# A change to a kernel

A Trainium2 kernel in raw Bass. Each change is traced through the code before it is run; then its result is given, and at the end why.

## The inputs

From the reference program:

~~~python
D_MODEL = 1024
BATCH = 1
SEQ = 256
DEPTH = 1
HG_HEADS = 4
HG_DK = 128
HG_DV = 128
HG_KEY_WIDTH = HG_HEADS * HG_DK
HG_WIDTH = HG_HEADS * HG_DV
HG_CHUNK = 64
MB_HEADS = 8
MB_DH = 64
MB_WIDTH = MB_HEADS * MB_DH
MB_BLOCK = 256
MB_TOPK = 3
MB_QCHUNK = 16
REL_BUCKETS = 32
REL_MAX_DIST = 128
N_GROUPS = 4
EXPERTS_PER_GROUP = 8
N_EXPERTS = N_GROUPS * EXPERTS_PER_GROUP
TOP_K = 2
EXPERT_HIDDEN = 512
MOE_BLOCK = 128
DN_ALPHA = (2.0 * DEPTH) ** 0.25
DN_BETA = (8.0 * DEPTH) ** -0.25
NORM_EPS = 1e-5
IN_SIZES = (HG_KEY_WIDTH, HG_KEY_WIDTH, HG_WIDTH, HG_WIDTH, MB_WIDTH, MB_WIDTH, MB_WIDTH, D_MODEL, D_MODEL)
IN_COLS = sum(IN_SIZES)
DEPTH_2 = 2
N_MIXERS = 4
N_META = 16
Q_BLOCK = 128
EPS = 1e-6
POOL_WINDOWS = (2, 4, 8, 16)
N_POOL_GROUPS = len(POOL_WINDOWS)
POOL_GROUP = D_MODEL // N_POOL_GROUPS
N_HEADS = 16
HEAD_DIM = D_MODEL // N_HEADS
MLA_HEADS = 16
MLA_Q_RANK = 384
MLA_KV_RANK = 256
MLA_NOPE = 64
MLA_ROPE = 32
MLA_V = 64
ROPE_THETA = 10000.0
def setup_inputs(seed=0):
    out = dict(first_inputs(seed))
    for name, value in second_inputs(seed + 1).items():
        if name != "x":
            out[name + "_2"] = value
    return out
def setup_inputs(seed=0):
    import zlib
    import numpy as np
    out = dict(_drawn_inputs(seed))
    spreads = {}
    factors = {'b_in': 3.787,
     'lb_logits': 5.752,
     'hg_norm_g': 3.24,
     'rel_bias': 3.893,
     'b_group': 4.096,
     'b_expert': 7.213,
     'ln2_b': 13.742,
     'norm_mix_2': 3.107,
     'norm_ffn_2': 3.443,
     'pool_scale_2': 3.699,
     'final_norm_2': 8.03}
    for name, (base, spread) in spreads.items():
        noise = np.random.default_rng([zlib.crc32(name.encode()), seed]).standard_normal(out[name].shape)
        drawn = base * np.exp(spread * noise) if base else spread * noise
        out[name] = __import__('jax').numpy.asarray(drawn.astype(out[name].dtype))
    for name, factor in factors.items():
        out[name] = (out[name] * factor).astype(out[name].dtype)
    return out
~~~

## The kernel

This version passes the check below. Parts that the changes do not touch are left out, as marked.

~~~python
import math
import numpy as np
import concourse.bass as bass
from concourse import mybir
F32 = mybir.dt.float32
F32R = mybir.dt.float32r
U32 = mybir.dt.uint32
I32 = mybir.dt.int32
ALU = mybir.AluOpType
ACT = mybir.ActivationFunctionType
AX = mybir.AxisListType.X
D = 1024
S = 256
NMETA = 16
L = S + NMETA
DFF = 2816
ALPHA = 2.0 ** 0.25
CAP = 64
KEEP = 40
NE = 32
OVR = S - KEEP
FAR = 1.0e6
BANDW = 416
POOLW = 4 * BANDW + 8 * L
HIDE = -(2.0 ** 99)
ATILES = ((0, 0, 256, 0), (128, 112, 144, 256), (256, 240, 16, 400))
AW = 416
CM = {}
# ... lines 29 to 33 left out
CMW = _at
PC = {}
# ... lines 36 to 39 left out
PCW = _at
# ... lines 41 to 43 left out
    def put(name, a):
        o, w = CM[name]
        cm[:, o:o + w] = a
# ... lines 47 to 86 left out
class Queue:
    def __init__(self, eng, sem):
        self.eng, self.sem, self.n, self.seen = eng, sem, 0, {}
    def wait(self, *tokens):
        for t in tokens:
            if t is not None and self.seen.get(t[0].name, 0) < t[1]:
                self.seen[t[0].name] = t[1]
                self.eng.wait_ge(t[0], t[1])
    def go(self, f):
        self.n += 1
        f(self.eng).then_inc(self.sem, 1)
        return self.sem, self.n
    def quiet(self, f):
        f(self.eng)
def build(nc, t, out):
    sems = []
    def sem(name):
        s = nc.alloc_semaphore(name)
        sems.append(s)
        return s
    pe, act, dve, pool, sp = (Queue(q, sem(n)) for q, n in (
        (nc.tensor, "s_pe"), (nc.scalar, "s_act"), (nc.vector, "s_dve"), (nc.gpsimd, "s_pool"), (nc.sync, "s_sp")))
    dma_count = {}
    def dma(q, dst, src, s, **kw):
        dma_count[s.name] = dma_count.get(s.name, 0) + 16
        q.quiet(lambda e: e.dma_start(dst, src, **kw).then_inc(s, 16))
        return s, dma_count[s.name]
    base = (nc.sbuf_base + 63) // 64 * 64
    KB = 1024
    def sb(name, cols, at, dt=F32, rows=128):
        return nc.alloc_sbuf_tensor_at(name, [rows, cols], dt, offset=base + at)
    def view(x, off, dims, p0=0, rows=128):
        a = x[:, :]
        w = a.ap[0][0]
        return bass.AP(tensor=a.tensor, offset=p0 * w + off, ap=[[w, rows]] + [list(v) for v in dims])
    PS = nc.alloc_psum_tensor("PS", [128, 4096], F32)
    def bank(b, off, *dims, p0=0, rows=128):
        return view(PS, 512 * b + off, dims, p0, rows)
    free = [None] * 8
    def mm(o, a, b, start, stop, last=False, **kw):
        f = lambda e: e.matmul(o, a, b, start=start, stop=stop, **kw)
        return pe.go(f) if last else pe.quiet(f)
    RN, HN = 6, 3
    raw = [sb(f"raw{i}", 2048, 8 * KB * i) for i in range(RN)]
    hi = [sb(f"hi{i}", 2048, 48 * KB + 8 * KB * i, F32R) for i in range(HN)]
    lo = [sb(f"lo{i}", 2048, 72 * KB + 8 * KB * i, F32R) for i in range(HN)]
# ... lines 133 to 136 left out
    A0 = 105 * KB
    def con(name, off=0, w=None, p0=0, rows=128):
        o, cw = CM[name]
        return view(cm, o + off, [[1, w or cw]], p0, rows)
    def par(name, i=0, w=1):
        return view(pc, PC[name][0] + i, [[1, w]])
    def warm(tok, x, off, n):
        pe.wait(tok, free[7])
        for i in range(n):
            r = mm(bank(7, 0, [1, 256]), view(x, off, [[1, 128]]), view(x, off, [[1, 256]]), True, True, last=(i == n - 1))
        free[7] = r
    units = []
    def tcols(w, rows, c0, n):
        return w[rows[0]:rows[1], c0:c0 + n].rearrange("(c p) n -> p c n", p=128)
    win = t["w_in"]
    for nm in ("f", "q", "i", "mq", "mk", "mv", "g"):
        c0 = {"q": 0, "f": 512, "i": 1024, "g": 1536, "mq": 2048, "mk": 2560, "mv": 3072}[nm]
        for j in range(2):
            units.append((nm, j, tcols(win, (0, D), c0 + 256 * j, 256), 256, 8))
    for nm, c0 in (("ga", 3584), ("gb", 4608)):
        for j in range(4):
            units.append((nm, j, tcols(win, (0, D), c0 + 256 * j, 256), 256, 8))
    for nm in ("w_proj_a", "w_proj_b"):
        for j in range(2):
            units.append((nm, j, tcols(t[nm], (0, 512), 512 * j, 512), 512, 4))
    for j in range(4):
        units.append(("w_out", j, tcols(t["w_out"], (0, D), 256 * j, 256), 256, 8))
    def gu(e):
        for j in range(4):
            units.append(("gu", (e, j), tcols(t["w_gate_up"][e], (256 * j, 256 * j + 256), 0, 1024), 1024, 2))
    def dn(e):
        for j in range(2):
            units.append(("dn", (e, j), tcols(t["w_down"][e], (256 * j, 256 * j + 256), 0, 1024), 1024, 2))
    for e in range(NE):
        gu(e)
# ... lines 172 to 174 left out
    def ffn_units(i):
        for f in range(11):
            units.append(("fg", (i, f), tcols(t["ffn_w_gate"][i], (0, D), 256 * f, 256), 256, 8))
            units.append(("fu", (i, f), tcols(t["ffn_w_up"][i], (0, D), 256 * f, 256), 256, 8))
        for c in range(4):
            for k in range(3):
                n = 8 if k < 2 else 6
                units.append(("fd", (i, c, k), tcols(t["ffn_w_down"][i], (1024 * k, 1024 * k + 128 * n), 256 * c, 256), 256, n))
    units.append(("pw", 0, t["pool_w"].rearrange("g (c p) n -> p (g c) n", p=128), 256, 8))
    ffn_units(0)
    for j in range(4):
        for i in range(3):
            units.append(("qkv", (i, j), tcols(t["sb_w_qkv"], (0, D), 1024 * i + 256 * j, 256), 256, 8))
    for j in range(4):
        units.append(("wo", j, tcols(t["sb_w_o"], (0, 768), 256 * j, 256), 256, 6))
    units.append(("wo", 4, tcols(t["sb_w_o"], (768, 1024), 0, 1024), 1024, 2))
    ffn_units(1)
    NU = len(units)
    s_raw = [sem(f"s_raw{i}") for i in range(RN)]
    loaded, hi_tok, lo_tok, used = {}, {}, {}, {}
    E0 = next(i for i, u in enumerate(units) if u[0] == "gu")
    EN = 5
    rbuf = lambda i: extra[i - E0] if E0 <= i < E0 + EN else raw[(i if i < E0 else i - EN) % RN]
    s_ex = [sem(f"s_ex{i}") for i in range(EN)]
    P0 = next(i for i, u in enumerate(units) if u[0] == "pw")
    s_g = [sem(f"s_g{i}") for i in range(4)]
    extra = {}
    def load(i):
        if i >= NU:
            return
        _, _, src, n, c = units[i]
        if i == P0:
            sp.wait((s_g[3], 16))
        prev = i - RN - EN if E0 + EN <= i < E0 + EN + RN else i - RN
        if prev >= 0:
            sp.wait(hi_tok[prev], lo_tok[prev])
        loaded[i] = dma(sp, view(rbuf(i), 0, [[n, c], [1, n]]), src, s_raw[(i if i < E0 else i - EN) % RN])
    state = {"prepped": 0, "next": 0}
    def prep():
        i = state["prepped"]
        if i >= NU:
            return
        state["prepped"] += 1
        kind, _, _, n, c = units[i]
        r, h, l = (view(x, 0, [[1, n * c]]) for x in (rbuf(i), hi[i % HN], lo[i % HN]))
        hf = view(hi[i % HN], 0, [[1, n * c]]).bitcast(F32)
        act.wait(loaded[i], used.get(i - HN))
        hi_tok[i] = act.go(lambda e: e.copy(h, r))
        q = pool if kind == "dn" and units[i][1][1] == 0 and i < P0 - 4 or i in (E0 + 1, E0 + 2, P0, P0 + 1, P0 + 2) else dve
        q.wait(loaded[i], hi_tok[i], used.get(i - HN))
        lo_tok[i] = q.go(lambda e: e.tensor_tensor(l, r, hf, ALU.subtract))
        if i < E0:
            load(i + RN if i + RN < E0 else i + RN + EN)
        elif i >= E0 + EN:
            load(i + RN)
    class Unit:
        pass
    def take(kind, tag, ahead=2):
        i = state["next"]
        state["next"] += 1
        assert units[i][0] == kind and units[i][1] == tag, (units[i][:2], kind, tag)
        while state["prepped"] <= min(i + ahead, NU - 1 if i >= P0 else P0 - 1):
            prep()
        pe.wait(hi_tok[i], lo_tok[i])
        u = Unit()
        n = units[i][3]
        u.i = i
        u.h = lambda k, c0, w: view(hi[i % HN], n * k + c0, [[1, w]])
        u.l = lambda k, c0, w: view(lo[i % HN], n * k + c0, [[1, w]])
        return u
    def release(u, tok):
        used[u.i] = tok
    def stationary_w(u, o, m, ks, xh, xl, start=True, stop=True, need=None):
        for n, k in enumerate(ks):
            if need is not None:
                pe.wait(*need[k])
            a, b = start and n == 0, stop and n == len(ks) - 1
            mm(o, u.h(n, 128 * m, 128), xh(k), a, False)
            mm(o, u.h(n, 128 * m, 128), xl(k), False, False)
            tok = mm(o, u.l(n, 128 * m, 128), xh(k), False, b, last=(n == len(ks) - 1))
        return tok
    def moving_w(u, o, c0, w, ks, xh, xl, start=True, stop=True):
        for n, k in enumerate(ks):
            a, b = start and n == 0, stop and n == len(ks) - 1
            mm(o, xh(k), u.h(n, c0, w), a, False)
            mm(o, xl(k), u.h(n, c0, w), False, False)
            tok = mm(o, xh(k), u.l(n, c0, w), False, b, last=(n == len(ks) - 1))
        return tok
    at = A0
    def area(name, cols, dt=F32, rows=128):
        nonlocal at
        x = sb(name, cols, at, dt, rows)
        at += 4 * cols
        return x
    XH, XL = area("XH", 2048, F32R), area("XL", 2048, F32R)
    QT, BT, KT, VA, GT = (area(n, 1024) for n in ("QT", "BT", "KT", "VA", "GT"))
    MQ, MK, MV = (area(n, 1024) for n in ("MQ", "MK", "MV"))
    SGA, SGB = area("SGA", 2048), area("SGB", 2048)
    D0, D1 = area("D0", 1024), area("D1", 1024)
    at -= 4096
    SL = area("SL", 1024)
    QE, KE = area("QE", 1024), area("KE", 1024)
    AA0, AA1 = area("AA0", 1024), area("AA1", 512)
    TT = [area(f"TT{i}", 512) for i in range(2)]
    PT = area("PT", 768)
# ... lines 280 to 282 left out
    SCN = sb("SCN", 1024, A0 + 4 * (2048 * 2 + 1024 * 8 + 4096 + 1024))
# ... lines 284 to 287 left out
    d_tab = nc.dram_tensor("d_tab", (8, 384), F32).ap()
    d_o = nc.dram_tensor("d_o", (NE * OVR, D), F32).ap()
    d_y = nc.dram_tensor("d_y", (NE * KEEP, D), F32).ap()
    s_x, s_c, s_p, s_r, s_scn, s_hot, s_xt = (sem(n) for n in ("s_x", "s_c", "s_p", "s_r", "s_scn", "s_hot", "s_xt"))
    s_x1 = sem("s_x1")
    tx = []
    for n in range(2):
        half = lambda x: view(x, 1024 * n, [[1, 1024]])
        tx.append(dma(act if n else sp, half(xraw), t["xT"][:, 1024 * n:1024 * n + 1024], (s_x, s_x1)[n]))
    load(0)
    load(1)
    tp = dma(act, pc[:, :], t["pc"], s_p)
    load(2)
    tscn = dma(act, SCN[:, :], t["scan"], s_scn)
    tr = dma(act, rowp[:, :], t["rows"], s_r)
    dma(act, rbs[:, :], t["rb"], s_hot)
    thot = dma(act, hot[:, :], t["hot"], s_hot)
    load(3)
    tcm = dma(act, cm[:, :], t["cm"], s_c)
    load(4)
    load(5)
    xs_ready = {}
    for n in range(2):
# ... lines 311 to 338 left out
    LB, OLB = 24, 28
# ... lines 340 to 342 left out
    def project_t(nm, j, evac):
        b = nproj[0] % 3
        nproj[0] += 1
        u = take(nm, j)
        pe.wait(free[b])
        for m in range(2):
            tok = stationary_w(u, bank(b, 256 * m, [1, 256]), m, range(8), xh, xl, need=xs_ready)
        release(u, tok)
        free[b] = evac(b, tok)
    def project_n(nm, j, row, evac):
        b = nproj[0] % 3
        nproj[0] += 1
        u = take(nm, j)
        pe.wait(free[b], txh, txl, tr, tcm)
        for i in range(2):
            o = bank(b, 256 * i, [1, 256])
            mm(o, con("ones", p0=0, rows=1), view(rowp, row + 256 * j, [[1, 256]], rows=1), True, False)
            tok = moving_w(u, o, 0, 256, range(8), xht(i), xlt(i), start=False)
        release(u, tok)
        free[b] = evac(b, tok)
    fk = {}
    def evac_f(j):
        def f(b, tok):
            act.wait(tok, tp, nb)
            for m in range(2):
                h = 2 * j + m
                act.go(lambda e: e.activation(view(BT, 256 * h, [[1, 256]]), bank(b, 256 * m, [1, 256]), ACT.Sigmoid, bias=par("b_in", 4 + h)))
                r = act.go(lambda e: e.activation(view(KT, 256 * h, [[1, 256]]), bank(b, 256 * m, [1, 256]), ACT.Sigmoid, bias=sm(32 + h), scale=-1.0))
                dve.wait(r, tlb)
                fk["k", h] = dve.go(lambda e: e.tensor_scalar(view(KT, 256 * h, [[1, 256]]), view(KT, 256 * h, [[1, 256]]), sm(OLB + h), None, ALU.mult))
                fk["f", h] = dve.go(lambda e: e.tensor_scalar(view(BT, 256 * h, [[1, 256]]), view(BT, 256 * h, [[1, 256]]), sm(OLB + h), sm(LB + h), ALU.mult, ALU.add))
            return r
        return f
    def evac_act(dst, bcol, func, key):
        def f(b, tok):
            act.wait(tok, tp)
            for m in range(2):
                r = act.go(lambda e, m=m: e.activation(dst(m), bank(b, 256 * m, [1, 256]), func, bias=par("b_in", bcol + m)))
            fk[key] = r
            return r
        return f
    def evac_tok(dst, key):
        def f(b, tok):
            dve.wait(tok)
            r = dve.go(lambda e: e.tensor_copy(dst, bank(b, 0, [256, 2], [1, 256])))
            fk[key] = r
            return r
        return f
    project_t("f", 0, evac_f(0))
    project_t("f", 1, evac_f(1))
    s_tab = sem("s_tab")
    s_tt = [sem("s_tt0"), sem("s_tt1")]
    pe.wait(thot)
    tk = mm(bank(7, 0, [1, 384], rows=8), rbs[:, :], hot[:, :], True, True, last=True)
# ... lines 397 to 399 left out
    act.wait(tk)
    ttab = dma(act, d_tab, wtab[:, :], s_tab)
    def toeplitz(pair, q):
        return dma(q, view(TT[pair % 2], 0, [[256, 2], [1, 256]]),
                   bass.AP(tensor=d_tab.tensor, offset=768 * pair, ap=[[1, 128], [384, 2], [1, 256]]), s_tt[pair % 2])
    act.wait(fk["f", 3])
# ... lines 406 to 408 left out
    DE = [D0, D1]
    LV = [128, 64, 32, 16, 8, 4, 2, 1, 0]
# ... lines 411 to 441 left out
    def level_m(n):
        m, d = LV[n], DE[n % 2]
        dve.wait(lev.get(("e", n)), fk["q", 1], fk["k", 3], fk["k", 1], lev.get("pe"), tz)
        if m == 128:
            lh = lambda x, o: view(x, o, [[256, 4], [1, 128]])
            dve.go(lambda e: e.tensor_tensor(lh(KE, 0), lh(KT, 0), lh(d, 0), ALU.mult))
            r = dve.go(lambda e: e.tensor_tensor(lh(QE, 128), lh(QT, 128), lh(d, 128), ALU.mult))
        elif m:
            half = lambda x, o: view(x, o, [[2 * m, 512 // m], [1, m]])
            dve.go(lambda e: e.tensor_tensor(half(KE, 0), half(KT, 0), half(d, 0), ALU.mult))
# ... lines 452 to 494 left out
    tt_tok = {0: toeplitz(0, pool), 1: toeplitz(1, pool)}
    for n, f in enumerate(work[1:]):
        if n < len(LV):
            level_m(n)
        f()
        if n < len(LV):
            level_s(n)
        if n + 2 < len(LV):
            level_d(n + 2)
    for h in range(4):
        dve.wait(fk["g", h // 2])
        fk["gn"] = dve.go(lambda e, h=h: e.tensor_scalar(view(GT, 256 * h, [[1, 256]]), view(GT, 256 * h, [[1, 256]]), par("hgn", h), None, ALU.mult))
    def gate(nm, j, c0, dst):
        project_t(nm, j, evac_act(lambda m: view(dst, 256 * (2 * j + m), [[1, 256]]), c0 + 2 * j, ACT.Sigmoid, (nm, j)))
    OT = sb("OT", 1024, A0 + 4 * (2048 * 2 + 1024 * 8 + 4096))
    SQ = QE
    OAH = sb("OAH", 1024, A0 + 4 * (2048 * 2), F32R)
    OAL = sb("OAL", 1024, A0 + 4 * (2048 * 2 + 1024), F32R)
    OBH = sb("OBH", 1024, A0 + 4 * (2048 * 2 + 2048), F32R)
    OBL = sb("OBL", 1024, A0 + 4 * (2048 * 2 + 3072), F32R)
# ... lines 515 to 521 left out
    to = dve.go(lambda e: e.tensor_copy(OT[:, :], bank(5, 0, [1, 1024])))
# ... lines 523 to 549 left out
    pool.wait(toh, tol)
    txt = dma(pool, view(xtok, 0, [[1024, 2], [1, 1024]]), t["x"][0].rearrange("(i p) n -> p i n", p=128), s_xt)
    gate("ga", 2, 28, SGA)
    gate("ga", 3, 28, SGA)
    moba = {"pt": [None, None], "sl": tol}
    def moba_scores(g):
        pe.wait(fk["mq", 0], fk["mq", 1], fk["mk", 0], fk["mk", 1], free[3], free[4])
        for a in range(2):
            p0 = 64 * a
            mq = lambda i: view(MQ, 256 * g + 128 * i, [[1, 128]], p0, 64)
            mm(bank(3 + a, 0, [1, 128]), mq(0), view(MK, 256 * g, [[1, 128]], p0, 64), True, True)
            r = mm(bank(3 + a, 128, [1, 256]), mq(1), view(MK, 256 * g, [[1, 256]], p0, 64), True, True, last=(a == 1))
        x = TT[g % 2]
        dve.wait(r, tt_tok[g], moba["sl"], moba["pt"][0], moba["pt"][1])
        r0 = dve.go(lambda e: e.scalar_tensor_tensor(view(SL, 0, [[384, 2], [1, 128]]), bank(3, 0, [512, 2], [1, 128]), 0.125,
                                                     view(x, 127, [[256, 2], [-1, 128]]), ALU.mult, ALU.add))
        r1 = dve.go(lambda e: e.scalar_tensor_tensor(view(SL, 128, [[384, 2], [1, 256]]), bank(3, 128, [512, 2], [1, 256]), 0.125,
                                                     view(x, 255, [[256, 2], [-1, 256]]), ALU.mult, ALU.add))
        free[3] = free[4] = r1
        if g + 2 < 4:
            pool.wait(r1)
            tt_tok[g + 2] = toeplitz(g + 2, pool)
        dve.wait(r1)
        dve.go(lambda e: e.tensor_reduce(sm(64, 2), view(SL, 0, [[384, 2], [1, 128]]), AX, ALU.max))
        r = dve.go(lambda e: e.tensor_reduce(sm(66, 2), view(SL, 128, [[384, 2], [1, 256]]), AX, ALU.max))
        dve.wait(r)
        r = dve.go(lambda e: e.tensor_scalar(sm(68, 4), sm(64, 4), -1.0, None, ALU.mult))
        act.wait(r)
        for a in range(2):
            for i in range(2):
                s = view(SL, 384 * a + 128 * i, [[1, 128 + 128 * i]])
                r = act.go(lambda e, s=s, c=68 + 2 * i + a, z=72 + 2 * i + a: e.activation(s, s, ACT.Exp, bias=sm(c), accum_out=sm(z)))
        dve.wait(r)
        r = dve.go(lambda e: e.reciprocal(sm(76, 4), sm(72, 4)))
        dve.wait(r)
        for a in range(2):
            for i in range(2):
                s = view(SL, 384 * a + 128 * i, [[1, 128 + 128 * i]])
                r = dve.go(lambda e, s=s, c=76 + 2 * i + a: e.tensor_scalar(s, s, sm(c), None, ALU.mult))
        moba["p"] = r
    def moba_out(g):
        pe.wait(moba["p"], tcm, free[5], free[6], free[7])
        tr_ = []
        for a in range(2):
            for c, s in ((0, 0), (128, 128), (256, 256)):
                r = pe.go(lambda e, c=c, s=s, a=a: e.transpose(bank(5 + a, c, [1, 128]), view(SL, 384 * a + s, [[1, 128]]), con("ident")))
            q = act if a else dve
            q.wait(r, moba.get("pv"))
            f = (lambda e, a=a: e.copy(view(PT, 384 * a, [[1, 384]]), bank(5 + a, 0, [1, 384]))) if a else \
                (lambda e, a=a: e.tensor_copy(view(PT, 384 * a, [[1, 384]]), bank(5 + a, 0, [1, 384])))
            free[5 + a] = q.go(f)
            tr_.append(free[5 + a])
            moba["pt"][a] = r
        pe.wait(*tr_)
        pe.wait(fk["mv", 0], fk["mv", 1])
        for a in range(2):
            h = 2 * g + a
            mm(bank(7, 0, [1, 256], p0=64 * a, rows=64), view(MV, 64 * h, [[1, 64]]), view(PT, 384 * a, [[1, 256]]), True, False)
            r = mm(bank(7, 128, [1, 128], p0=64 * a, rows=64), view(MV, 512 + 64 * h, [[1, 64]]), view(PT, 384 * a + 256, [[1, 128]]), False, True, last=(a == 1))
        moba["pv"] = r
        act.wait(r, tol)
        rh = act.go(lambda e: e.copy(view(OBH, 256 * g, [[1, 256]]), bank(7, 0, [1, 256])))
        dve.wait(rh)
        free[7] = dve.go(lambda e: e.tensor_tensor(view(OBL, 256 * g, [[1, 256]]), bank(7, 0, [1, 256]),
                                                   view(OBH, 256 * g, [[1, 256]]).bitcast(F32), ALU.subtract))
        moba["hl"] = (rh, free[7])
    moba_scores(0)
    for g in range(4):
        gate("gb", g, 36, SGB)
        moba_out(g)
        if g < 3:
            moba_scores(g + 1)
    def load_extra(n, off, *toks):
        extra[n] = sb(f"EX{n}", 2048, A0 + off * KB)
        _, _, src, w, c = units[E0 + n]
        sp.wait(*toks)
        loaded[E0 + n] = dma(sp, view(extra[n], 0, [[w, c], [1, w]]), src, s_ex[n])
    load_extra(0, 40, moba["hl"][1], moba["p"], moba["pv"])
    load_extra(2, 80)
    load_extra(3, 64)
    load_extra(4, 88)
    MXH = sb("MXH", 2048, A0, F32R)
    MXL = sb("MXL", 2048, A0 + 8192, F32R)
    xdone = used[state["next"] - 1]
    mix, mix_need = {}, {}
    for w, src, sg, need in (("w_proj_a", (OAH, OAL), SGA, (toh, tol)), ("w_proj_b", (OBH, OBL), SGB, moba["hl"])):
        for j in range(2):
            b = 0 if j == 0 else 2
            u = take(w, j)
            pe.wait(*need)
            pe.wait(free[b], free[b + 1])
            for m in range(4):
                tok = stationary_w(u, bank(b + m // 2, 256 * (m % 2), [1, 256]), m, range(4),
                                   lambda k: view(src[0], 256 * k, [[1, 256]]), lambda k: view(src[1], 256 * k, [[1, 256]]))
            release(u, tok)
            dve.wait(tok, fk["ga", 3], fk["gb", 3])
            for n in range(2):
                at2 = 1024 * j + 512 * n
                s = view(sg, at2, [[1, 512]])
                r = dve.go(lambda e: e.tensor_tensor(s, bank(b + n, 0, [1, 512]), s, ALU.mult))
                free[b + n] = r
                if w == "w_proj_b":
# ... lines 652 to 666 left out
    LG = sb("LG", 1024, A0 + 56 * KB)
    LBT = sb("LBT", 1024, A0 + 60 * KB)
    s_ln, s_ln2 = sem("s_ln"), sem("s_ln2")
    def bcast_row(q, dst, src, s_ln):
        return dma(q, dst[:, :], bass.AP(tensor=src.tensor, offset=src.offset, ap=[[0, 128], [1, 1024]]), s_ln)
    load_extra(1, 48, *mix_need[3], *mix_need[7])
    WR = sb("WR", 288, A0 + 29 * KB)
    s_wr = sem("s_wr")
    act.wait(*mix_need[7])
    bcast_row(act, LG, t["ln1_g"], s_ln)
    tln = bcast_row(act, LBT, t["ln1_b"], s_ln)
    twr = dma(act, WR[:, :], t["wr"], s_wr)
    wu = {}
    for j, i, ks in ((0, 0, (0, 4)), (0, 1, (0, 4)), (0, 0, (4, 8)), (0, 1, (4, 8)), (1, 0, (0, 8)), (1, 1, (0, 8)),
                     (2, 0, (0, 8)), (3, 0, (0, 8)), (2, 1, (0, 8)), (3, 1, (0, 8))):
        if j not in wu:
            wu[j] = take("w_out", j, ahead=1 if j == 3 else 2)
        b = 4 + 2 * i + j // 2
# ... lines 685 to 701 left out
    RTR = sb("RTR", 1024, A0 + 24 * KB)
    ST = sb("ST", 64, A0 + 28 * KB)
    def layer_norm(i, xin, g, b, tok, tl, reads=None):
        o = view(xin, 1024 * i, [[1, 1024]])
        st = lambda c, w: view(ST, 32 * i + c, [[1, w]])
        dve.wait(tok)
        dve.go(lambda e: e.bn_stats(st(0, 6), view(xin, 1024 * i, [[1, 512]])))
        r = dve.go(lambda e: e.bn_stats(st(6, 6), view(xin, 1024 * i + 512, [[1, 512]])))
        dve.wait(r)
        r = dve.go(lambda e: e.bn_aggr(st(12, 2), st(0, 12)))
        dve.wait(r)
        r = dve.go(lambda e: e.tensor_scalar(st(14, 1), st(13, 1), 1e-5, None, ALU.add))
        dve.wait(r)
        r = dve.go(lambda e: e.reciprocal(st(14, 1), st(14, 1)))
        act.wait(r)
        r = act.go(lambda e: e.activation(st(14, 1), st(14, 1), ACT.Sqrt))
        dve.wait(r)
        r = dve.go(lambda e: e.tensor_scalar(o, o, st(12, 1), st(14, 1), ALU.subtract, ALU.mult))
        dve.wait(r, tl)
        r = dve.go(lambda e: e.tensor_tensor(o, o, g, ALU.mult))
        q = dve if i else pool
        q.wait(r, tl)
        return q.go(lambda e: e.tensor_tensor(o, o, b[:, :], ALU.add))
    x1_tok = []
    for i in range(2):
        dve.wait(mix["o", i], txt)
        r = dve.go(lambda e, i=i: e.scalar_tensor_tensor(view(X1, 1024 * i, [[1, 1024]]), view(xtok, 1024 * i, [[1, 1024]]), ALPHA,
                                                         bank(4 + 2 * i, 0, [1, 1024]), ALU.mult, ALU.add))
        free[4 + 2 * i] = free[5 + 2 * i] = r
        x1_tok.append(layer_norm(i, X1, LG[:, :], LBT, r, tln))
        prep()
    wout_done = used[state["next"] - 1]
    X1T = sb("X1T", 2048, A0 + 32 * KB)
    LT = sb("LT", 256, A0 + 30 * KB + 256, rows=36)
    lt_tok = []
    pe.wait(twr, free[4], tr)
    for i in range(2):
        pe.wait(x1_tok[i])
        pe.wait(free[2 * i], free[2 * i + 1])
        for k in range(8):
            f = lambda e: e.transpose(bank(2 * i, 128 * k, [1, 128]), view(X1, 1024 * i + 128 * k, [[1, 128]]), con("ident"))
            r = pe.go(f) if k == 7 else pe.quiet(f)
        act.wait(r)
        free[2 * i] = free[2 * i + 1] = act.go(lambda e, i=i: e.copy(view(X1T, 128 * i, [[256, 8], [1, 128]]), bank(2 * i, 0, [128, 8], [1, 128])))
        pe.wait(free[2 * i])
        o = bank(4, 128 * i, [1, 128], rows=36)
        mm(o, view(rowp, 1024, [[1, 36]], rows=1), con("ones", rows=1), True, False)
        for k in range(8):
            r = mm(o, view(WR, 36 * k, [[1, 36]]), view(X1T, 256 * k + 128 * i, [[1, 128]]), False, k == 7, last=(k == 7))
        act.wait(r)
        lt_tok.append(act.go(lambda e: e.copy(view(LT, 128 * i, [[1, 128]], rows=36), o)))
        act.wait(wout_done)
        h, l, x = (view(y, 1024 * i, [[1, 1024]]) for y in (X1H, X1L, X1))
# ... lines 755 to 764 left out
    UI = sb("UI", 64, A0 + 28 * KB + 256, U32)
    OV, OD, OVM, MAXC = 680, 684, 688, 692
# ... lines 767 to 810 left out
    GW = 700
# ... lines 812 to 835 left out
    DP = 694
    dve.go(lambda e: e.tensor_scalar(rt(OV, [1, 4]), rt(RA, [1, 4]), float(KEEP), None, ALU.is_ge))
    r = dve.go(lambda e: e.scalar_tensor_tensor(rt(DP, [1, 4]), rt(EF, [1, 4]), float(CAP), rt(RA, [1, 4]), ALU.mult, ALU.add))
    dve.wait(r)
    tdst = dve.go(lambda e: e.scalar_tensor_tensor(rt(DST, [1, 4]), rt(OV, [1, 4]), FAR, rt(DP, [1, 4]), ALU.mult, ALU.add))
    dve.wait(tdst)
    def row_numbers():
        dve.go(lambda e: e.scalar_tensor_tensor(rt(DP, [1, 4]), rt(EF, [1, 4]), float(KEEP), rt(RA, [1, 4]), ALU.mult, ALU.add))
        dve.go(lambda e: e.tensor_scalar(rt(OVM, [1, 4]), rt(RA, [1, 4]), float(KEEP), None, ALU.is_lt))
        r = dve.go(lambda e: e.scalar_tensor_tensor(rt(OD, [1, 4]), rt(EF, [1, 4]), float(OVR), rt(RA, [1, 4]), ALU.mult, ALU.add))
        dve.wait(r)
        dve.go(lambda e: e.tensor_tensor(rt(ROW, [1, 4]), rt(DP, [1, 4]), rt(OVM, [1, 4]), ALU.mult))
        r = dve.go(lambda e: e.scalar_tensor_tensor(rt(OD, [1, 4]), rt(OD, [1, 4]), float(-KEEP), rt(OV, [1, 4]), ALU.add, ALU.mult))
        dve.wait(r)
        dve.go(lambda e: e.tensor_copy(view(UI, 32, [[1, 4]]), rt(ROW, [1, 4])))
        r = dve.go(lambda e: e.tensor_copy(view(UI, 36, [[1, 4]]), rt(OD, [1, 4])))
        dve.wait(r)
        dve.go(lambda e: e.scalar_tensor_tensor(rt(OD, [1, 4]), rt(OVM, [1, 4]), -FAR, rt(OD, [1, 4]), ALU.mult, ALU.add))
        r = dve.go(lambda e: e.tensor_reduce(rt(MAXC, [1, 1]), rt(CNT, [1, 32]), AX, ALU.max))
        dve.wait(r)
        r = dve.go(lambda e: e.tensor_scalar(rt(MAXC, [1, 1]), rt(MAXC, [1, 1]), float(KEEP), None, ALU.is_gt))
        dve.wait(r)
        return dve.go(lambda e: e.tensor_copy(view(flag, 0, [[1, 1]]), rt(MAXC, [1, 1])))
    XS = [sb(f"XS{i}", 4096, A0 + 41 * KB + 16 * KB * i, F32R) for i in range(2)]
    SS = [sb(f"SS{i}", 512, A0 + 73 * KB + 2 * KB * i, F32R) for i in range(2)]
    SF = sb("SF", 512, A0 + 29 * KB)
    DG = sb("DG", 8, A0 + 31 * KB)
    T1 = sb("T1", 1024, A0 + 77 * KB, rows=64)
    G1 = sb("G1", 1024, A0 + 81 * KB, rows=64)
    HM = sb("HM", 512, A0 + 85 * KB, rows=64)
    T2 = sb("T2", 1024, A0 + 87 * KB, rows=64)
    YY = [sb(f"YY{i}", 1024, A0 + 91 * KB + 4 * KB * i, rows=64) for i in range(2)]
    HT = [sb(f"HT{i}", 512, A0 + 32 * KB + 2 * KB * i, F32R) for i in range(2)]
    GB, DB, TB, SB_ = 0, 2, 4, (5, 6)
    xs_tok, xs_free, ss_free = {}, [None, None], [None, None]
    ex = {}
    def select(g):
        x = SS[g % 2]
        q = pool if g else dve
        q.wait(tdst, tcm, ss_free[g % 2], ex.get("dg"))
        r = q.go(lambda e: e.tensor_scalar(view(DG, 0, [[1, 4]]), rt(DST, [1, 4]), float(-256 * g), None, ALU.add))
        q.wait(r, ex.get("sf"))
        for i in range(2):
            rs = q.go(lambda e, i=i: e.tensor_scalar(view(SF, 256 * i, [[1, 256]]), con("iota"), view(DG, 2 * i, [[1, 1]]), None, ALU.is_equal))
            r2 = q.go(lambda e, i=i: e.tensor_scalar(view(x, 256 * i, [[1, 256]]), con("iota"), view(DG, 2 * i + 1, [[1, 1]]), None, ALU.is_equal))
        q.wait(r2)
        ex["dg"] = r2
        r = q.go(lambda e: e.tensor_tensor(x[:, :], x[:, :].bitcast(F32), SF[:, :], ALU.add))
        ex["sf"] = r
        ex["sel", g] = r
    def gather(g, ks):
        for k in ks:
            b = SB_[k % 2]
            pe.wait(ex["sel", g], tx1h, tx1l, free[b])
            for half, x in ((0, X1H), (1, X1L)):
                for i in range(2):
                    r = mm(bank(b, 256 * half, [1, 256]), view(x, 1024 * i + 128 * k, [[1, 128]]), view(SS[g % 2], 256 * i, [[1, 256]]),
                           i == 0, i == 1, last=(half == 1 and i == 1))
            act.wait(r, xs_free[g % 2])
            free[b] = act.go(lambda e, b=b, k=k: e.copy(view(XS[g % 2], 512 * k, [[64, 2], [128, 4], [1, 64]]), bank(b, 0, [256, 2], [64, 4], [1, 64])))
            xs_tok[g, k] = free[b]
            if k == 7:
                ss_free[g % 2] = r
                ex["last_gather"] = r
    def up(e):
        g = e // 4
        for j in range(4):
            u = take("gu", (e, j))
            if j == 0:
                pe.wait(free[GB], free[GB + 1])
            for kk in range(2):
                k = 2 * j + kk
                pe.wait(xs_tok[g, k])
                x = view(XS[g % 2], 512 * k + 128 * (e % 4), [[1, 128]])
                for c in range(2):
                    o = bank(GB + c, 0, [1, 512])
                    mm(o, x, u.h(kk, 512 * c, 512), k == 0, False)
                    tok = mm(o, x, u.l(kk, 512 * c, 512), False, k == 7, last=(kk == 1 and c == 1))
            release(u, tok)
        if e % 4 == 3:
            xs_free[g % 2] = tok
        act.wait(tok, ex.get("g1"))
        ra = act.go(lambda q: q.copy(T1[:, :], bank(GB, 0, [1, 1024], p0=64, rows=64)))
        dve.wait(ra, ex.get("hm"))
        r = dve.go(lambda q: q.tensor_tensor(G1[:, :], bank(GB, 0, [1, 1024], rows=64), T1[:, :], ALU.add))
        free[GB] = free[GB + 1] = ex["g1"] = r
    def gate_hidden(e):
        act.wait(ex["g1"])
        r = act.go(lambda q: q.activation(view(T1, 0, [[1, 512]], rows=64), view(G1, 0, [[1, 512]], rows=64), ACT.Silu))
        dve.wait(r, ex.get("tr"))
        ex["hm"] = ex["g1"] = dve.go(lambda q: q.tensor_tensor(HM[:, :], view(T1, 0, [[1, 512]], rows=64), view(G1, 512, [[1, 512]], rows=64), ALU.mult))
    def turn(e):
        pe.wait(ex["hm"], free[TB])
        for k in range(4):
            f = lambda q, k=k: q.transpose(bank(TB, 64 * k, [1, 64]), view(HM, 128 * k, [[1, 128]], rows=64), con("ident", w=64, rows=64))
            r = pe.go(f) if k == 3 else pe.quiet(f)
        ex["tr"] = r
        x = HT[e % 2]
        act.wait(r, ex.get(("down", e - 2)))
        ra = act.go(lambda q: q.copy(view(x, 0, [[128, 4], [1, 64]]), bank(TB, 0, [64, 4], [1, 64])))
        dve.wait(ra, ex.get(("down", e - 2)))
        rb = dve.go(lambda q: q.tensor_tensor(view(x, 64, [[128, 4], [1, 64]]), bank(TB, 0, [64, 4], [1, 64]), view(x, 0, [[128, 4], [1, 64]]).bitcast(F32), ALU.subtract))
        free[TB] = rb
        ex["ht", e] = (ra, rb)
    s_y = [sem("s_y0"), sem("s_y1")]
    y_tok = {}
    def down(e):
        x = HT[e % 2]
        for j in range(2):
            u = take("dn", (e, j))
            if j == 0:
                pe.wait(free[DB], free[DB + 1], *ex["ht", e])
                if e + 1 < NE:
                    gate_hidden(e + 1)
            for kk in range(2):
                k = 2 * j + kk
                for c in range(2):
                    o = bank(DB + c, 0, [1, 512])
                    s = view(x, 128 * k, [[1, 128]])
                    mm(o, s, u.h(kk, 512 * c, 512), k == 0, False)
                    tok = mm(o, s, u.l(kk, 512 * c, 512), False, k == 3, last=(kk == 1 and c == 1))
            release(u, tok)
        ex["down", e] = tok
        act.wait(tok, ex.get("t2"))
        ex["t2c"] = act.go(lambda q: q.copy(T2[:, :], bank(DB, 0, [1, 1024], p0=64, rows=64)))
    def store(e):
        dve.wait(ex["t2c"], y_tok.get(e - 2))
        y = YY[e % 2]
        r = dve.go(lambda q: q.tensor_tensor(y[:, :], bank(DB, 0, [1, 1024], rows=64), T2[:, :], ALU.add))
        free[DB] = free[DB + 1] = ex["t2"] = r
        pool.wait(r)
        y_tok[e] = dma(pool, d_y[KEEP * e:KEEP * (e + 1), :], view(y, 0, [[1, 1024]], rows=KEEP), s_y[e % 2])
    PM = sb("PM", POOLW, A0 + 41 * KB)
    LROW = sb("LROW", 2048, A0 + 65 * KB, rows=1)
    LB2 = sb("LB2", 1024, A0 + 73 * KB)
    MT = sb("MT", 1024, A0 + 81 * KB, rows=NMETA)
    s_pm, s_mt = sem("s_pm"), sem("s_mt")
    nb_ = 4 * BANDW + 4 * L
    late = (((PM, 0, 128, nb_), t["pool"]), ((PM, nb_, NMETA, 4 * L), t["pool_m"]), ((LROW, 0, 1, 1024), t["ln2_g"]),
            ((LROW, 1024, 1, 1024), t["ln2_b"]), ((MT, 0, NMETA, D), t["meta"]))
    def load_late(start, n, s_):
        (x, off, rows, w), src = late[n]
        if len(src.shape) == 1:
            src = src.rearrange("(o n) -> o n", o=1)
        return start(view(x, off, [[1, w]], rows=rows), src, s_)
    to_act = lambda dst, src, s_: dma(act, dst, src, s_)
    act.wait(*[free[4], rd])
    select(0)
# ... lines 984 to 1007 left out
    store(NE - 1)
    act.wait(ex["g1"])
    tmt = load_late(to_act, 4, s_mt)
    RR = [sb(f"RR{i}", 1024, A0 + 4 * KB * i) for i in range(4)]
    pool.wait(trow, y_tok[NE - 2], y_tok[NE - 1], ex["last_gather"], ex["t2"])
    rr_tok = []
    for n in range(4):
        pool.quiet(lambda e: e.indirect_dma_start(RR[n][:, :], None, d_y, bass.IndirectOffsetOnAxis(ap=view(UI, 32 + n, [[1, 1]]), axis=0)).then_inc(s_g[n], 16))
        rr_tok.append((s_g[n], 16))
    s_ov = [sem(f"s_ov_{n}") for n in ("pe", "act", "dve", "pool", "sp")]
    s_ore = sem("s_ore")
    s_ow, s_oy, s_og = sem("s_ow"), sem("s_oy"), [sem(f"s_og{i}") for i in range(4)]
    before = [(q.sem, q.n) for q in (pe, act, dve, pool)] + rr_tok + [tln2, tpm, tmt]
    engines = (nc.tensor, nc.scalar, nc.vector, nc.gpsimd, nc.sync)
    for q in (pe, act, dve, pool, sp):
        q.wait(trow)
    over = nc.values_load(view(flag, 0, [[1, 1]], rows=1).bitcast(I32), min_val=0, max_val=1)
    with nc.If(over > 0):
# ... lines 1026 to 1028 left out
        GUW = sb("GUW", 8192, A0 + 41 * KB)
        DNW = sb("DNW", 4096, A0 + 85 * KB)
        XG = sb("XG", 8 * OVR, A0 + 32 * KB)
        OS_ = sb("OS_", 2 * OVR, A0 + 73 * KB)
        OT_ = sb("OT_", 512, A0 + 75 * KB)
        OG = sb("OG", 512, A0 + 77 * KB)
        OY = sb("OY", 512, A0 + 29 * KB)
        OX = sb("OX", OVR, A0 + 31 * KB)
        nc.all_engine_barrier()
        with nc.Fori(0, NE) as ei:
            ope, oact, odve, opool, osp = (Queue(q, x) for q, x in zip(engines, s_ov))
            nd = [0]
            def odma(q, dst, src, s_, n):
                q.eng.dma_start(dst, src).then_inc(s_, 16)
                return s_, n
            odma(osp, view(GUW, 0, [[1024, 8], [1, 1024]]), t["w_gate_up"][bass.ds(ei, 1)].rearrange("o (c p) n -> p (o c) n", p=128), s_ow, 16)
# ... lines 1045 to 1053 left out
            def omm(o, a, b, start, stop):
                return ope.go(lambda e: e.matmul(o, a, b, start=start, stop=stop))
# ... lines 1056 to 1099 left out
        odve.wait(r)
        nc.sync.wait_ge(odve.sem, odve.n)
        for n in range(5):
            load_late(lambda dst, src, s_: nc.sync.dma_start(dst, src).then_inc(s_, 16), n, s_ore)
        nc.sync.wait_ge(s_ore, 16 * 5)
        nc.all_engine_barrier()
    AX2 = sb("AX2", 2048, A0 + 57 * KB)
    XRH = sb("XRH", 2048, A0 + 85 * KB, F32R)
    XRL = sb("XRL", 2048, A0 + 93 * KB, F32R)
    MTH = sb("MTH", 1024, A0 + 65 * KB, F32R, rows=NMETA)
    MTL = sb("MTL", 1024, A0 + 77 * KB, F32R, rows=NMETA)
    PMR = sb("PMR", POOLW, A0 + 41 * KB, F32R)
    pmr = lambda off, w, rows=128: view(PMR, off, [[1, w]], rows=rows)
    SCR = sb("SCR", 1024, A0 + 89 * KB, rows=NMETA)
    HH = sb("HH", 8 * L, A0 + 32 * KB)
    HW = 4 * 8 * L
    s_m = sem("s_m")
    act.wait(ex["down", NE - 1])
    tmeta = dma(act, view(HH, 0, [[L, 8], [1, NMETA]]), t["metaT"].rearrange("p (c n) -> p c n", c=8), s_m)
    act.wait(tx1l, xs_free[1])
    tax = act.go(lambda e: e.activation(AX2[:, :], X1[:, :], ACT.Copy, scale=ALPHA))
    act.wait(tpm)
    act.go(lambda e: e.copy(view(PMR, 0, [[1, 4 * BANDW]]), view(PM, 0, [[1, 4 * BANDW]])))
    tpmr = act.go(lambda e: e.copy(view(PMR, nb_, [[1, 4 * L]], rows=NMETA), view(PM, nb_, [[1, 4 * L]], rows=NMETA)))
    def token_rms(key, src, h, l, rows, tok, dead, scratch):
        c = 80 + 2 * key
        s1, s2 = (view(small, c + i, [[1, 1]], rows=rows) for i in range(2))
        act.wait(tok, *dead)
        r = act.go(lambda e: e.activation(scratch, src, ACT.Square, accum_out=s1))
        dve.wait(r)
        r = dve.go(lambda e: e.tensor_scalar(s2, s1, 1.0 / D, 1e-6, ALU.mult, ALU.add))
# ... lines 1131 to 1134 left out
        act.wait(r)
        rh = act.go(lambda e: e.activation(h, src, ACT.Copy, scale=s2))
        dve.wait(rh)
        return rh, dve.go(lambda e: e.scalar_tensor_tensor(l, src, s2, h.bitcast(F32), ALU.mult, ALU.subtract))
    pe.wait(tln2, *free[4:8])
    for n in range(4):
        r = mm(bank(4 + n, 0, [1, 512]), con("ones", rows=1), view(LROW, 512 * n, [[1, 512]], rows=1), True, True, last=True)
    LG2 = bank(4, 0, [1, 1024])
    act.wait(r, ex["last_gather"])
    tln2 = free[6] = free[7] = act.go(lambda e: e.copy(LB2[:, :], bank(6, 0, [1, 1024])))
    dve.wait(tln2)
    mt_tok = token_rms(2, MT[:, :], MTH[:, :], MTL[:, :], NMETA, tmt, (tln2, ex["last_gather"], ex["g1"], ex["t2"], y_tok[NE - 1], y_tok[NE - 2]), SCR[:, :])
    x2_tok, xr_tok = [], {}
    for i in range(2):
# ... lines 1149 to 1160 left out
    AH = sb("AH", 8 * L + 128, A0, F32R)
    AL = sb("AL", 8 * L + 128, A0 + 9 * KB, F32R)
    RS = sb("RS", L, A0 + 18 * KB)
    SQ1 = sb("SQ1", L, A0 + 18 * KB + 1088)
    SQS = sb("SQS", L, A0 + 18 * KB + 2176)
    PF = sb("PF", 8 * L, A0 + 22 * KB)
    AM = sb("AM", 128 + AW, A0 + 22 * KB)
    FH = sb("FH", 22 * L, A0 + 41 * KB, F32R)
    FL = sb("FL", 22 * L, A0 + 41 * KB + 88 * L, F32R)
# ... lines 1170 to 1188 left out
    for k in range(8):
        g = k // 2
        b = (4 + k) % 8
        pe.wait(free[b])
        for n, (h, l, col, off, rows) in enumerate(((XRH, XRL, 0, BANDW * g + 128, 128), (XRH, XRL, 1024, BANDW * g, 128),
                                                    (MTH, MTL, 0, nb_ + L * g, NMETA))):
            for x in (h, l):
# ... lines 1196 to 1212 left out
    class Norm:
        def __init__(self, gname, gi, afree, q0=0, half=True):
            self.g, self.gi, self.afree, self.q0, self.half = gname, gi, afree, q0, half
            self.need = {}
            self.sq = None
# ... lines 1218 to 1236 left out
        def factors(self, b):
            q0 = self.q0
            pe.wait(self.sq, free[b])
            ss["mm"] = r = mm(bank(b, 0, [1, L - q0]), con("ones"), tc(SQS, 0, q0), True, True, last=True)
            dve.wait(r)
            r = dve.go(lambda e: e.tensor_scalar(tc(RS, 0, q0), bank(b, 0, [1, L - q0]), 1.0 / D, 1e-6, ALU.mult, ALU.add))
            free[b] = r
            dve.wait(r)
            r = dve.go(lambda e: e.reciprocal(tc(RS, 0, q0), tc(RS, 0, q0)))
            act.wait(r)
            self.rs = act.go(lambda e: e.activation(tc(RS, 0, q0), tc(RS, 0, q0), ACT.Sqrt))
            return self.rs
        def columns(self, b, tiles, col):
            pe.wait(self.sq, free[b])
            for n, (p0, w) in enumerate(tiles):
                r = mm(bank(b, n, [1, 1], rows=w), view(SQS, p0, [[1, w]]), con("ones", w=1), True, True, last=True)
            ss["mm"] = r
            for n, (p0, w) in enumerate(tiles):
                v = view(small, col + n, [[1, 1]], rows=w)
                dve.wait(r)
# ... lines 1257 to 1284 left out
    def ffn(i, cur, nxt, q0, tiles=None):
        w = L - q0
        fh = {}
        for f in range(11):
            bb = 4 * (f % 2)
            for which, nm in enumerate(("fg", "fu")):
                u = take(nm, (i, f))
                for m in range(2):
# ... lines 1293 to 1296 left out
                if which == 0:
                    gtok = tok
                elif f == 0:
                    cur.factors(7)
            x = F2[f % 2]
# ... lines 1302 to 1304 left out
            flat = view(x, 0, [[1, 2 * w]])
            dve.wait(gtok, cur.rs, fh.get(f - 2))
            r = dve.go(lambda e, xa=xa, bb=bb: e.tensor_tensor(xa, pair(bb), rs, ALU.mult))
            free[bb] = free[bb + 1] = r
# ... lines 1309 to 1338 left out
        return tok
    s_am = sem("s_am")
    act.wait(*pooled[3])
    tam = dma(act, AM[:, :], t["am"], s_am)
    AMR = sb("AMR", 128 + AW, A0 + 22 * KB, F32R)
    amr = lambda off, w: view(AMR, off, [[1, w]])
# ... lines 1345 to 1350 left out
    EE = [sb(f"EE{i}", 2 * AW, A0 + 73 * KB + 8 * AW * i) for i in range(2)]
    PP = [sb(f"PP{i}", 2 * AW, A0 + 73 * KB + 8 * AW * (2 + i)) for i in range(2)]
# ... lines 1353 to 1359 left out
    PB_ = (6, 7)
    def qkv_unit(i, j):
        u = take("qkv", (i, j))
        if i < 2:
# ... lines 1364 to 1368 left out
            def evac():
                dve.wait(tok, cur.rs, pe_f)
                dst = view(Q2, 512 * j, [[S, 2], [1, w]]) if i == 0 else view(K2, 768 * j, [[384, 2], [1, w]])
                r = dve.go(lambda e: e.scalar_tensor_tensor(dst, bank(pb, 0, [512, 2], [1, w]), 0.125 if i == 0 else 1.0, view(RS, q0, [[0, 2], [1, w]]), ALU.mult, ALU.mult))
                free[pb] = free[pb + 1] = qk[i, j] = r
            if j == 0:
                first.append(evac)
            if (i, j) == (1, 0):
                cur.factors(5)
                cur.rc = cur.columns(4, ((0, 128), (128, 128), (256, 16)), 96)
                for f in first:
                    f()
            elif j:
                evac()
        else:
# ... lines 1384 to 1397 left out
    def att_scores(g):
# ... lines 1399 to 1406 left out
        E, P, z = EE[g % 2], PP[g % 2], bank(b, 0, [512, 2], [1, AW])
        act.wait(r, att.get(("pv", g - 2)), att.get(("sp", g - 2)))
        r = act.go(lambda e: e.activation(two(E), z, ACT.Abs))
        act.wait(r)
        r = act.go(lambda e: e.activation(two(E), two(E), ACT.Exp, scale=-1.0))
        act.wait(r)
        r = act.go(lambda e: e.activation(two(E), two(E), ACT.Ln, bias=1.0))
        dve.wait(r, att.get(("r", g - 2)))
        att["sp", g] = dve.go(lambda e: e.scalar_tensor_tensor(two(P), z, 0.0, two(E), ALU.max, ALU.add))
    def att_decay(g):
        b = 2 * (g % 2)
        P = PP[g % 2]
        pe.wait(att["sp", g])
        kw = dict(skip_group_check=True)
        for w in range(2):
# ... lines 1422 to 1428 left out
        att["r", g] = r
        act.wait(r, att["sp", g])
        free[b] = free[b + 1] = att["a", g] = act.go(lambda e: e.activation(two(EE[g % 2]), bank(b, 0, [512, 2], [1, AW]), ACT.Exp))
    def att_out(g):
        bo = 4 + g % 2
        A = EE[g % 2]
        pe.wait(att["a", g], qk[2, g // 2], free[bo])
        for w in range(2):
            for n, (k0, q0, wd, c) in enumerate(ATILES):
                rows = 128 if n < 2 else 16
                r = mm(bank(bo, q0, [1, wd], p0=64 * w, rows=64), view(V2, 1024 * n + 64 * (2 * g + w), [[1, 64]], rows=rows),
# ... lines 1440 to 1447 left out
    def wo_unit(j):
        u = take("wo", j)
        ks = range(6) if j < 4 else range(6, 8)
        for m in range(2 if j < 4 else 8):
# ... lines 1452 to 1454 left out
            tok = stationary_w(u, bank(b, 0, [1, S]), m, ks, lambda k: view(OH2, S * k, [[1, S]]), lambda k: view(OL2, S * k, [[1, S]]), need=o_tok)
            dve.wait(tok, att.get(("wo", k)))
            free[b] = r = att["wo", k] = dve.go(lambda e: e.tensor_tensor(tc(HH, k, NMETA), bank(b, 0, [1, S]), tc(HH, k, NMETA), ALU.add))
            if j == 4 and k:
# ... lines 1459 to 1482 left out
    FO = sb("FO", 8 * L, A0)
    pe_f = ffn(1, cur, nxt, NMETA)
    OUTB = sb("OUTB", 2048, A0 + 22 * KB)
# ... lines 1486 to 1495 left out
    for n in range(4):
# ... lines 1497 to 1500 left out
        x = q.go(f)
        sp.wait(x)
        fin.append(dma(sp, out[0, 128 * i:128 * (i + 1), 512 * c:512 * c + 512], o, s_o[n]))
    sp.wait(*fin)
    sp.wait(ttab, y_tok[NE - 1], y_tok[NE - 2])
    assert state["next"] == NU
def layout(inputs):
# ... lines 1508 to 1528 left out
def kernel(**inputs):
    import concourse.bacc as _bacc
    from concourse.bass_utils import run_bass_kernel_spmd as _run
    nc = _bacc.Bacc("TRN2", target_bir_lowering=False, num_devices=1)
    arrays, args = {}, {}
    for name, a in layout(inputs).items():
        arrays[f"in_{name}_dram"] = a
        args[name] = nc.dram_tensor(f"in_{name}_dram", a.shape, mybir.dt.from_np(a.dtype), kind="ExternalInput").ap()
    out = nc.dram_tensor("out_0_dram", (1, S, D), F32, kind="ExternalOutput").ap()
    build(nc, args, out)
    r = _run(nc, [arrays], core_ids=[0])
    return r.results[0]["out_0_dram"]
~~~

## The check

Each version is built for the chip and then run in the instruction-level simulator with its race detector on. The run must end, and the outputs must be finite and agree with the reference within bounds. A version can fail by a data race, a semaphore race, a deadlock, NaN or inf, wrong values, a read of memory that it has not written, or a refusal by the build. The simulator fills memory that was never written with NaN and refuses most reads of bytes that still belong to an earlier tile. The race detector takes semaphore waits and drains, with what follows from them, as order. Queue order serves between TensorE's matmuls and transposes, except in the row-tile case below; on another engine it does not order a compute instruction's write after an earlier compute instruction's read, whatever the distance. It also counts as data races, when nothing orders them, two engines on one PSUM bank and 32-partition quadrant, reads included; two matmuls from different row tiles of one tiling mode into one bank and quadrant; and two Pool instructions in which different Q7 cores both read or both write the same 16 partitions, the cores being counted from each operand's start partition. A wait on an engine's compute instruction covers its earlier compute instructions. Most reads of SBUF or PSUM bytes last written under another tensor's name are refused, padding included.

## Change 1, to the kernel above

~~~diff
--- before.py
+++ after.py
@@ -193,22 +193,24 @@
     s_raw = [sem(f"s_raw{i}") for i in range(RN)]
     loaded, hi_tok, lo_tok, used = {}, {}, {}, {}
     E0 = next(i for i, u in enumerate(units) if u[0] == "gu")
-    EN = 5
-    rbuf = lambda i: extra[i - E0] if E0 <= i < E0 + EN else raw[(i if i < E0 else i - EN) % RN]
-    s_ex = [sem(f"s_ex{i}") for i in range(EN)]
+    EXTRA = {E0: 0, E0 + 1: 1, E0 + 2: 2, E0 + 9: 3, E0 + 10: 4, E0 + 11: 5}
+    in_ring = [i for i in range(NU) if i not in EXTRA]
+    ring_at = {i: n for n, i in enumerate(in_ring)}
+    rbuf = lambda i: extra[EXTRA[i]] if i in EXTRA else raw[ring_at[i] % RN]
+    s_ex = [sem(f"s_ex{i}") for i in range(len(EXTRA))]
+    extra = {}
     P0 = next(i for i, u in enumerate(units) if u[0] == "pw")
     s_g = [sem(f"s_g{i}") for i in range(4)]
-    extra = {}
-    def load(i):
-        if i >= NU:
+    def load(n):
+        if n >= len(in_ring):
             return
-        _, _, src, n, c = units[i]
+        i = in_ring[n]
+        _, _, src, w, c = units[i]
+        if n >= RN:
+            sp.wait(hi_tok[in_ring[n - RN]], lo_tok[in_ring[n - RN]])
         if i == P0:
             sp.wait((s_g[3], 16))
-        prev = i - RN - EN if E0 + EN <= i < E0 + EN + RN else i - RN
-        if prev >= 0:
-            sp.wait(hi_tok[prev], lo_tok[prev])
-        loaded[i] = dma(sp, view(rbuf(i), 0, [[n, c], [1, n]]), src, s_raw[(i if i < E0 else i - EN) % RN])
+        loaded[i] = dma(sp, view(rbuf(i), 0, [[w, c], [1, w]]), src, s_raw[n % RN])
     state = {"prepped": 0, "next": 0}
     def prep():
         i = state["prepped"]
@@ -223,10 +225,8 @@
         q = pool if kind == "dn" and units[i][1][1] == 0 and i < P0 - 4 or i in (E0 + 1, E0 + 2, P0, P0 + 1, P0 + 2) else dve
         q.wait(loaded[i], hi_tok[i], used.get(i - HN))
         lo_tok[i] = q.go(lambda e: e.tensor_tensor(l, r, hf, ALU.subtract))
-        if i < E0:
-            load(i + RN if i + RN < E0 else i + RN + EN)
-        elif i >= E0 + EN:
-            load(i + RN)
+        if i in ring_at:
+            load(ring_at[i] + RN)
     class Unit:
         pass
     def take(kind, tag, ahead=2):
@@ -620,14 +620,15 @@
         if g < 3:
             moba_scores(g + 1)
     def load_extra(n, off, *toks):
+        i = next(i for i in EXTRA if EXTRA[i] == n)
         extra[n] = sb(f"EX{n}", 2048, A0 + off * KB)
-        _, _, src, w, c = units[E0 + n]
+        _, _, src, w, c = units[i]
         sp.wait(*toks)
-        loaded[E0 + n] = dma(sp, view(extra[n], 0, [[w, c], [1, w]]), src, s_ex[n])
+        loaded[i] = dma(sp, view(extra[n], 0, [[w, c], [1, w]]), src, s_ex[n])
     load_extra(0, 40, moba["hl"][1], moba["p"], moba["pv"])
     load_extra(2, 80)
     load_extra(3, 64)
-    load_extra(4, 88)
+    load_extra(5, 88)
     MXH = sb("MXH", 2048, A0, F32R)
     MXL = sb("MXL", 2048, A0 + 8192, F32R)
     xdone = used[state["next"] - 1]
@@ -730,6 +731,7 @@
         free[4 + 2 * i] = free[5 + 2 * i] = r
         x1_tok.append(layer_norm(i, X1, LG[:, :], LBT, r, tln))
         prep()
+    load_extra(4, 56, *x1_tok)
     wout_done = used[state["next"] - 1]
     X1T = sb("X1T", 2048, A0 + 32 * KB)
     LT = sb("LT", 256, A0 + 30 * KB + 256, rows=36)
@@ -856,7 +858,7 @@
         r = dve.go(lambda e: e.tensor_scalar(rt(MAXC, [1, 1]), rt(MAXC, [1, 1]), float(KEEP), None, ALU.is_gt))
         dve.wait(r)
         return dve.go(lambda e: e.tensor_copy(view(flag, 0, [[1, 1]]), rt(MAXC, [1, 1])))
-    XS = [sb(f"XS{i}", 4096, A0 + 41 * KB + 16 * KB * i, F32R) for i in range(2)]
+    XS = [sb(f"XS{i}", 4096, A0 + 40 * KB + 16 * KB * i, F32R) for i in range(2)]
     SS = [sb(f"SS{i}", 512, A0 + 73 * KB + 2 * KB * i, F32R) for i in range(2)]
     SF = sb("SF", 512, A0 + 29 * KB)
     DG = sb("DG", 8, A0 + 31 * KB)
@@ -892,6 +894,8 @@
                     r = mm(bank(b, 256 * half, [1, 256]), view(x, 1024 * i + 128 * k, [[1, 128]]), view(SS[g % 2], 256 * i, [[1, 256]]),
                            i == 0, i == 1, last=(half == 1 and i == 1))
             act.wait(r, xs_free[g % 2])
+            if g == 1:
+                act.wait(*[x[E0 + n] for x in (hi_tok, lo_tok) for n in (9, 10)])
             free[b] = act.go(lambda e, b=b, k=k: e.copy(view(XS[g % 2], 512 * k, [[64, 2], [128, 4], [1, 64]]), bank(b, 0, [256, 2], [64, 4], [1, 64])))
             xs_tok[g, k] = free[b]
             if k == 7:
@@ -956,7 +960,7 @@
                     tok = mm(o, s, u.l(kk, 512 * c, 512), False, k == 3, last=(kk == 1 and c == 1))
             release(u, tok)
         ex["down", e] = tok
-        act.wait(tok, ex.get("t2"))
+        act.wait(tok, ex.get("t2"), hi_tok[E0 + 11], lo_tok[E0 + 11])
         ex["t2c"] = act.go(lambda q: q.copy(T2[:, :], bank(DB, 0, [1, 1024], p0=64, rows=64)))
     def store(e):
         dve.wait(ex["t2c"], y_tok.get(e - 2))
~~~

### Trace

1. The diff, in order.
   - Staging map: `EXTRA` gives units E0, E0+1, E0+2, E0+9, E0+10, E0+11 the buffers 0 to 5. All others go to `raw[ring_at[i] % 6]`. There are now six `s_ex` semaphores.
   - `load(n)` takes a ring position instead of a unit number.
   - `prep` calls `load(ring_at[i] + RN)` only for ring units.
   - `load_extra` looks its unit up through `EXTRA`. The 88 KB buffer is now number 5.
   - New `load_extra(4, 56, *x1_tok)`.
   - `XS` moves from 41 and 57 KB to 40 and 56 KB.
   - `gather` with g == 1 waits for the hi and lo tokens of E0+9 and E0+10.
   - `down` waits for those of E0+11 before writing T2.

2. Ring arithmetic. Units below E0 keep position i. E0+3 to E0+8 take positions E0 to E0+5, and E0+12 takes E0+6. The initial `load(0)` to `load(5)` have n < RN and wait for nothing. Position E0 is loaded by the prep of unit E0-6, position E0+5 by that of E0-1, and position E0+6 (unit E0+12) by that of E0+3. In each case `in_ring[n - RN]` is the unit just prepped, so its tokens exist. At the end `n >= len(in_ring)` returns. P0 sits at P0-6 and is called from the prep of unit P0-6, as before.

3. Is a raw buffer overwritten early, or its semaphore raced? `sp.wait(hi_tok[...], lo_tok[...])` names both readers of the same slot, position n-6. The hi copy itself waited for `loaded`, so the previous 16 on `s_raw[n % RN]` had arrived. Each `s_ex` is incremented once. No race here.

4. The s_g wait now follows the slot wait. It is still on SP, before the P0 DMA. Only ring loads come behind it on SP until the indirect gathers are issued on Pool, and units up to P0-1 were loaded earlier. No cycle comes from the swap.

5. Map in KB from A0. XH 0, XL 8, QT 16, BT 20, KT 24, VA 28, GT 32, MQ 36, MK 40, MV 44, SGA 48, SGB 56, D0 64, SL 68, QE 72, KE 76, AA0 80, AA1 84, TT0 86, TT1 88, PT 90 to 93. EX0 is 40-48, EX1 48-56, EX2 80-88, EX3 64-72, EX4 56-64, EX5 88-96. EX3 and EX5 are loaded at the same place with the same waits as before. Only the unit differs, and every "gu" and "dn" unit is 1024 × 2 = 2048 columns, so the size fits.

6. EX4 at 56-64 lies on LG (56-60) and LBT (60-64). Who still reads those? `layer_norm` reads LG on DVE. It reads LBT on Pool for i = 0 and on DVE for i = 1. `x1_tok` holds the Pool token and the last DVE token, and a wait on an engine's compute instruction covers its earlier compute instructions. All LG and LBT reads are closed before the DMA. `tln` had landed before those reads.

7. Could that SP wait stall its own producers? x1_tok needs mix results from the w_out units, whose loads are ahead on SP. It also needs LG and LBT from the ACT queue. The two `prep()` calls in the loop handle E0+1 and E0+2, with EX1 and EX2 already issued. The count: `take("w_out", 3, ahead=1)` preps up to E0, and then one each. No cycle.

8. EX3 now lives until the prep of E0+9 instead of E0+3. Which tensor is written in 64-72 meanwhile? XS1 at 56-72 covers all of EX3 and EX4. SS starts at 73. XS1's first writer is gather(1, k) on ACT, behind `act.wait(*[x[E0 + n] ...(9, 10)])`. Queue order on ACT would not close the write after the hi read, but the wait names hi as well as lo. hi waited for the DMA. For g = 3 the order follows. The access is closed once the tokens exist.

9. Do they exist when gather(1, k) is traced? The loop is left out. `down(e)` calls `gate_hidden(e + 1)`, so up(e+1) comes before down(e), and units run gu0 (E0..3), gu1 (4..7), dn0 (8, 9), gu2 (10..13). `take` of dn(0,0) preps up to E0+10. The last take of up(1), E0+7, preps only up to E0+9. So a gather(1, k) traced before down(0) would give a KeyError for E0+10. One traced after its first take would not. The printed lines do not place the calls. gather(1) is first needed by up(4), which leaves room after down(0), down(1) and down(2).

10. EX5 (88-96, E0+11) lies under T2 87-91, YY0 91-95 and YY1 95-99. T2 is written by ACT in `down`, after `hi_tok[E0 + 11], lo_tok[E0 + 11]`. Token existence in down(0): take(dn(0,1)) is i = E0+9 with ahead 2, so prep runs to E0+11 exactly. The tokens exist. Its hi waits `used` of E0+8, already released, and its lo is on DVE behind nothing that awaits this T2 copy. YY0 is written by DVE after `ex["t2c"]`, which sits behind those waits on ACT. YY1 comes later. G1 (81-85) and HM (85-87) stay off EX5.

11. XS0 moved to 40-56. It covers EX0 and EX1 exactly; the old 41-57 touched the same two. k = 0 still falls in EX0, and EX1 now begins at k = 4 where it used to begin in k = 3, so the first writes into EX1 come no earlier. The order comes from `ex["sel", 0]` on DVE, which follows lo of E0, and for Pool's lo of E0+1 from tokens in part left out; that pair of accesses is not new. Below 40 sits X1T, 2048 columns at 32-40, ending at 40 exactly.

12. Later tenants. PM is 3840 columns = 15360 bytes, 41 KB to 56 KB exactly, so it meets XS0 only, not the moved XS1. Had PM been one column larger, its load would touch XS1. LROW 65-73 met XS1 before and still does. AX2 57-65 waits `xs_free[1]`.

13. HH is 8 × 272 × 4 = 8704 bytes, 32 to 40.5 KB, and now shares 512 bytes with XS0. The metadata DMA's last run ends at 7616 + 64 = 7680 bytes, below 40 KB, and waits `ex["down", NE - 1]`. The later HH writes come after PE transposes of X1. XS0's last readers are matmuls of up(27), earlier on PE. Closed.

14. Names and scopes. The comprehensions in `gather` and `load_extra` have their own `x`, `n` and `i`. `extra[n]` for n = 3, 4, 5 is filled before the preps of E0+9 to E0+11. `loaded[E0+10]` is set before the routing phase. `EN` has no printed use left.

15. Forecast. No fault follows from the printed lines. The riskiest new access is gather(1, k) writing XS1 over EX3 and EX4. The new ACT wait on the four tokens closes it, provided the unseen loop traces it after the prep of E0+10. T2 over EX5 is closed by the E0+11 wait, whose tokens exist just in time. A pass is expected, with the unseen gather position as the remaining risk.

Verdict before the run: it passes the check (chance of passing: 77 in 100).

### Result

The version passed the check.

## Why change 1 passed

A near version failed with a data race:

~~~text
RaceCondition: Single-core race (core 0)
WRITE(XS0_2674) without proper synchronization with prior op WRITE(EX4_2537) that updates s_ex4 to 16, but this WRITE only waited on s_ex4 >= 0. The prior op is SDMA packets on HWDGE queue of SP (qSPDynamicHW) engines 0,1,2,3,4,5,6,7,8,9,10,11,12,13,14,15 (#42 on engine 0).
Prior Instruction I-2540 :  SP DMACopy wait:S[s_dve]>=189 out=[dt.float32@EX4_2537_set:[[2048, 128], [1024, 2], [1, 1024]]] in=[dt.float32@in_w_gate_up_dram_set+2097152:[[1024, 128], [131072, 2], [1, 1024]]] queue=qSPDynamicHW mode=Copy oob_is_err=True cce_op=AluOpType.bypass single_packet=False ant_dge_precooked=True  update:S[s_ex4]+=16
[cut]
~~~

From that version to this one (the hunks that bear on the fault; one other is left out):

~~~diff
--- before.py
+++ after.py
@@ -859,5 +859,5 @@
         dve.wait(r)
         return dve.go(lambda e: e.tensor_copy(view(flag, 0, [[1, 1]]), rt(MAXC, [1, 1])))
-    XS = [sb(f"XS{i}", 4096, A0 + 41 * KB + 16 * KB * i, F32R) for i in range(2)]
+    XS = [sb(f"XS{i}", 4096, A0 + 40 * KB + 16 * KB * i, F32R) for i in range(2)]
     SS = [sb(f"SS{i}", 512, A0 + 73 * KB + 2 * KB * i, F32R) for i in range(2)]
     SF = sb("SF", 512, A0 + 29 * KB)
@@ -895,4 +895,6 @@
                            i == 0, i == 1, last=(half == 1 and i == 1))
             act.wait(r, xs_free[g % 2])
+            if g == 1:
+                act.wait(*[x[E0 + n] for x in (hi_tok, lo_tok) for n in (9, 10)])
             free[b] = act.go(lambda e, b=b, k=k: e.copy(view(XS[g % 2], 512 * k, [[64, 2], [128, 4], [1, 64]]), bank(b, 0, [256, 2], [64, 4], [1, 64])))
             xs_tok[g, k] = free[b]
~~~

`EX4` is new in the region that the gathered tokens use. `load_extra(4, 56, *x1_tok)` fills 56 to 64 KB above A0, and unit E0+10 reads it much later. The near version had `XS0` at 41 to 57 KB. Its last slice, k = 7, covers 55 to 57 KB, so it overlaps the first 1 KB of `EX4`.

The message names that pair: `WRITE(XS0_2674)` against the SP DMA `WRITE(EX4_2537)`, with "only waited on s_ex4 >= 0". The write is likely the ACT copy of `gather(0, 7)`. Nothing made that copy wait for the DMA.

In the passing version `A0 + 40 * KB + 16 * KB * i` ends `XS0` at 56 KB, exactly where `EX4` starts. `XS1`, now 56 to 72 KB, covers `EX4` and `EX3`. Its first writes come in group 1, after `for n in (9, 10)` has made ACT wait for the hi and lo tokens of both units. Those copies had themselves waited for the loads.

The deciding rule comes from the check and the message: an SP DMA's write and an engine's later write to the same bytes need a semaphore wait between them. The Trainium skill's DMA page likewise makes the completion semaphore the sign that data has landed. No run of a version that lacks only the group 1 wait is shown.

On a chip. No chip run of this version is shown, and a pass in the simulator leaves that open.

The trace in hindsight. The forecast was right. Steps 8 and 11 decided it: step 8 closes `XS1` over `EX3` and `EX4` with the new wait, and step 11 ends `XS0` at 56 KB. Step 11 did not say that the old end at 57 KB would have hit `EX4`, which is the near version's fault.



Steps 9 and 11 rested on left-out lines. The pass settles for the simulator that `gather(1, k)` is traced after the prep of E0+10, and that the Pool read of `EX1` is ordered. The unit order assumed in step 9 is partly confirmed: the message's source offset 2097152 is two experts of 1048576 elements, so E0+10 is gate-up unit (2, 0).

To carry over. When a staging buffer is kept alive longer or moved into a reused region, compute the byte range of each tensor written there before its last reader. For every overlap, even 1 KB, find a wait that covers both the load and its readers.
